# A change to a kernel

A Trainium2 kernel in Tile. Each change is traced through the code before it is run; then its result is given, and at the end why.

## The inputs

From the reference program:

~~~python
D_MODEL = 2048
BATCH = 1
SEQ = 512
DEPTH = 1
CONV_WIDTH = D_MODEL // 2
CONV_KERNEL = 31
ATTN_WIDTH = D_MODEL - CONV_WIDTH
N_HEADS = 16
HEAD_DIM = ATTN_WIDTH // N_HEADS
MIX_WIDTH = CONV_WIDTH + ATTN_WIDTH
DILATED_PATTERNS = ((128, 1), (512, 4), (2048, 16))
SPLITS = (CONV_WIDTH, CONV_WIDTH, CONV_WIDTH, ATTN_WIDTH, ATTN_WIDTH, ATTN_WIDTH, ATTN_WIDTH)
IN_WIDTH = sum(SPLITS)
SPLIT_POINTS = tuple(int(i) for i in np.cumsum(SPLITS)[:-1])
RMS_EPS = 1e-6
LN_EPS = 1e-5
MASK_VALUE = -1e30
kernel_name = "hybrid_conformer_conv_dilated_attn"
_drawn_inputs = setup_inputs
def setup_inputs(seed: int = 0) -> dict:
    key = jax.random.key(seed)
    ks = jax.random.split(key, 13)
    f32 = jnp.float32
    nrm = lambda k, shape, scale: jax.random.normal(k, shape, f32) * scale
    return {
        "x": nrm(ks[0], (BATCH, SEQ, D_MODEL), 1.0),
        "norm_g": 1.0 + nrm(ks[1], (DEPTH, D_MODEL), 0.02),
        "w_in": nrm(ks[2], (DEPTH, D_MODEL, IN_WIDTH), D_MODEL ** -0.5),
        "conv_w": nrm(ks[3], (DEPTH, CONV_KERNEL, CONV_WIDTH), CONV_KERNEL ** -0.5),
        "conv_b": nrm(ks[4], (DEPTH, CONV_WIDTH), 0.01),
        "conv_norm_g": 1.0 + nrm(ks[5], (DEPTH, CONV_WIDTH), 0.02),
        "conv_norm_b": nrm(ks[6], (DEPTH, CONV_WIDTH), 0.01),
        "conv_pw_w": nrm(ks[7], (DEPTH, CONV_WIDTH, CONV_WIDTH), CONV_WIDTH ** -0.5),
        "conv_pw_b": nrm(ks[8], (DEPTH, CONV_WIDTH), 0.01),
        "q_norm_g": 1.0 + nrm(ks[9], (DEPTH, HEAD_DIM), 0.02),
        "k_norm_g": 1.0 + nrm(ks[10], (DEPTH, HEAD_DIM), 0.02),
        "w_out": nrm(ks[11], (DEPTH, MIX_WIDTH, D_MODEL), MIX_WIDTH ** -0.5),
    }
def setup_inputs(seed=0):
    import zlib
    import numpy as np
    out = dict(_drawn_inputs(seed))
    spreads = {}
    factors = {'norm_g': 6.809,
     'conv_b': 36.335,
     'conv_norm_g': 33.959,
     'conv_norm_b': 64.0,
     'conv_pw_b': 52.396,
     'q_norm_g': 8.0,
     'k_norm_g': 8.0}
    for name, (base, spread) in spreads.items():
        noise = np.random.default_rng([zlib.crc32(name.encode()), seed]).standard_normal(out[name].shape)
        drawn = base * np.exp(spread * noise) if base else spread * noise
        out[name] = jnp.asarray(drawn.astype(out[name].dtype))
    for name, factor in factors.items():
        out[name] = (out[name] * factor).astype(out[name].dtype)
    return out
~~~

## The kernel

This version passes the check below.

~~~python
import math
from contextlib import ExitStack
import numpy as np
import concourse.bass as bass
import concourse.tile as tile
from concourse import mybir
from concourse._compat import with_exitstack
F32 = mybir.dt.float32
R32 = mybir.dt.float32r
F16 = mybir.dt.float16
I32 = mybir.dt.int32
AF = mybir.ActivationFunctionType
OP = mybir.AluOpType
AX = mybir.AxisListType
P = 128
S = 512
D = 2048
C = 1024
KC = D // P
NT = S // P
TAPS = 31
DH = 64
KP = 2
WF = 3
SLOTS = 22
LP = 5
WARM = 8
HP_SPLIT = 20
NORM_SLOT = 1
NORM_WAIT = 4
LAG_V = 4
RATES = {"conv": (2.1, 1.25), "att": (1.25, 1.1)}
RMS_EPS = 1e-6
LN_EPS = 1e-5
QK_SHIFT = 10
P_SHIFT = 14
V_SHIFT = 14
KINDS = ["vg"] * 4 + ["q", "k", "v", "bg"] * 2 + ["ag"] * 2
def count_table():
    d = 384 + np.arange(P)[:, None] - np.arange(S)[None, :]
    n = np.zeros(d.shape)
    for window, step in ((128, 1), (512, 4), (2048, 16)):
        n += (d >= 0) & (d <= window) & (d % step == 0)
    return np.where(n > 0, np.log(np.maximum(n, 1.0)), -1e30).astype(np.float32)
@with_exitstack
def layer(ctx: ExitStack, tc: tile.TileContext, xt, w1, w2, w3, g_in, conv_w, conv_b,
          ln_g, ln_b, pw_b, q_g, k_g, table, out):
    nc = tc.nc
    V, A, G, T = nc.vector, nc.scalar, nc.gpsimd, nc.tensor
    pool = lambda name, bufs, **kw: ctx.enter_context(tc.tile_pool(name=name, bufs=bufs, **kw))
    PS = bass.MemoryType.PSUM
    const = pool("const", 1)
    wf_pool = pool("wf", WF)
    wh_pool = pool("wh", 3)
    wl_pool = pool("wl", 3)
    slots = pool("slots", SLOTS)
    tmp = pool("tmp", 4)
    small = pool("small", 4)
    qk_pool = pool("qk", 3)
    v_pool = pool("v", 1)
    att = pool("att", 2)
    lin_ps = pool("lin_ps", LP, space=PS)
    s_ps = pool("s_ps", 7 - LP, space=PS)
    o_ps = pool("o_ps", 1, space=PS)
    def slot(name):
        return slots.tile([P, S], F32, name=name, tag="slot")
    def temp(name, dt=F32, shape=None):
        return tmp.tile(shape or [P, S], dt, name=name, tag="tmp")
    ones = const.tile([P, P], F32, name="ones")
    V.memset(ones, 1.0)
    gcol = const.tile([P, KC], F32, name="gcol")
    nc.scalar.dma_start(gcol, g_in)
    A.activation(small.tile([P, 1], F32, name="warm", bufs=1), ones[:, 0:1], AF.Copy)
    cw = const.tile([P, 8, TAPS], F32, name="cw")
    cb = const.tile([P, 8], F32, name="cb")
    lng = const.tile([P, 8], F32, name="lng")
    lnb = const.tile([P, 8], F32, name="lnb")
    pwb = const.tile([P, 8], F32, name="pwb")
    qg = const.tile([P, DH], F32, name="qg")
    kg = const.tile([P, DH], F32, name="kg")
    tab = const.tile([P, S], F32, name="tab")
    wz = const.tile([P, P], F16, name="wz")
    G.memset(wz, 0.0)
    wps = s_ps.tile([P, S], F32, name="ps_s")
    for _ in range(WARM):
        T.matmul(wps, wz, wz[:, None, :].to_broadcast([P, NT, P]), start=True, stop=True)
    def load_consts():
        for t, src in ((cw, conv_w), (cb, conv_b), (lng, ln_g), (lnb, ln_b), (pwb, pw_b), (tab, table)):
            nc.sync.dma_start(t, src)
        for t, src in ((qg, q_g), (kg, k_g)):
            nc.gpsimd.dma_start(t, src.partition_broadcast(P))
    half = const.tile([P, 1], F32, name="half")
    G.memset(half, -0.5)
    jp = temp("jp", I32, [P, P])
    G.iota(jp, pattern=[[1, P]], base=0, channel_multiplier=-1)
    ident = const.tile([P, P], F16, name="ident")
    V.tensor_scalar(ident, jp, 0.0, None, op0=OP.is_equal)
    gmax = const.tile([P, 1], F32, name="gmax")
    ginv = const.tile([P, 1], F32, name="ginv")
    gp = qg
    sc = const.tile([P, 1], F32, name="sc")
    nsc = const.tile([P, 1], F32, name="nsc")
    def rsqrt(ap):
        G.tensor_tensor(ap, ap, half.to_broadcast(list(ap.shape)), op=OP.pow)
    def pow2_floor(ap):
        V.tensor_scalar(ap, ap, 1e-30, None, op0=OP.max)
        V.tensor_scalar(ap.bitcast(I32), ap.bitcast(I32), 0x7F800000, None, op0=OP.bitwise_and)
    def score_consts():
        V.tensor_mul(gp, qg, kg)
        V.tensor_reduce(gmax, gp, axis=AX.X, op=OP.max, apply_absolute_value=True)
        pow2_floor(gmax)
        V.reciprocal(ginv, gmax)
        V.tensor_scalar(gp, gp, ginv, None, op0=OP.mult)
        f = 2.0 ** (-2 * QK_SHIFT) * DH ** -0.5
        V.tensor_scalar(sc, gmax, f, None, op0=OP.mult)
        V.tensor_scalar(nsc, gmax, -f, None, op0=OP.mult)
        V.tensor_scalar(tab, tab, ginv, 1.0 / f, op0=OP.mult, op1=OP.mult)
    steps = [(w1, g, p, KINDS[g]) for g in range(14) for p in range(KC // KP)]
    steps += [(w2, g, p, "pw") for g in range(2) for p in range(8 // KP)]
    steps += [(w3, g, p, "wo") for g in range(4) for p in range(KC // KP)]
    loaded, parts = {}, {}
    def load(s):
        if s < len(steps):
            w, g, p, _ = steps[s]
            t = wf_pool.tile([P, KP, S], F32, name="wf")
            if s == 0:
                for kk in range(KP):
                    nc.sync.dma_start(t[:, kk, :], w[g, :, kk, :])
            else:
                nc.sync.dma_start(t, w[g, :, p * KP:(p + 1) * KP, :])
            loaded[s] = t
    def split(s):
        if s < len(steps):
            t = loaded.pop(s)
            h = wh_pool.tile([P, KP, S], R32, name="wh")
            l = wl_pool.tile([P, KP, S], R32, name="wl")
            for c in [slice(kk, kk + 1) for kk in range(KP)] if s == 0 else [slice(0, KP)]:
                A.activation(h[:, c, :], t[:, c, :], AF.Copy)
                V.tensor_tensor(l[:, c, :], t[:, c, :], h[:, c, :].bitcast(F32), op=OP.subtract)
            parts[s] = (h, l)
    def split_rows(src, h, l):
        A.activation(h, src, AF.Copy)
        V.tensor_tensor(l, src, h.bitcast(F32), op=OP.subtract)
    big = pool("big", 2 * KC)
    def rows(name):
        return big.tile([P, S], R32, name=name, tag="big")
    hh, hl = [], []
    xacc = slot("xacc")
    xin = {}
    def fetch_x(k):
        if k < KC:
            xin[k] = slot("x")
            nc.sync.dma_start(xin[k], xt[k * P:(k + 1) * P, :])
    def split_x(k):
        if k >= KC:
            return
        x = xin.pop(k)
        h = rows(f"hh{k}")
        l = rows(f"hl{k}")
        g = gcol[:, k:k + 1]
        A.activation(h, x, AF.Copy, scale=g)
        V.scalar_tensor_tensor(l, x, g, h.bitcast(F32), op0=OP.mult, op1=OP.subtract)
        hh.append(h)
        hl.append(l)
        squares.append((k, x))
    squares = []
    def square_x():
        while squares:
            k, x = squares.pop(0)
            if k == 0:
                A.activation(xacc, x, AF.Square)
            else:
                A.activation(x, x, AF.Square)
                G.tensor_tensor(xacc, xacc, x, op=OP.add)
    rstd = const.tile([P, NT], F32, name="rstd")
    rrow = const.tile([P, S], F32, name="rrow")
    def token_rsqrt(acc, n, eps, col, row):
        pt = s_ps.tile([P, S], F32, name="ps_s")
        for t in range(NT):
            T.matmul(pt[:, 2 * t:2 * t + 2], acc[:, t * P:(t + 1) * P], ones[:, 0:2], start=True, stop=True)
        V.tensor_scalar(col, pt[:, 0:2 * NT].rearrange("p (t two) -> p t two", two=2)[:, :, 0], 1.0 / n, eps,
                        op0=OP.mult, op1=OP.add)
        rsqrt(col)
        yield
        ps = s_ps.tile([P, S], F32, name="ps_s")
        diag = temp("diag")
        for t in range(NT):
            V.tensor_scalar(diag[:, t * P:(t + 1) * P], ident, col[:, t:t + 1], None, op0=OP.mult)
        T.matmul(ps, ones, diag, start=True, stop=True)
        A.activation(row, ps, AF.Copy)
    def tri(ps, a, b, first, last):
        (ah, al), (bh, bl) = a, b
        T.matmul(ps, ah, bh, start=first, stop=False)
        T.matmul(ps, ah, bl, start=False, stop=False)
        T.matmul(ps, al, bh, start=False, stop=last)
    u, cv, bg, ag = {}, {}, {}, {}
    qs, ks, vs = {}, {}, {}
    oscale = {}
    glu = {}
    def evac_vg(g, m, ps):
        i = 2 * g + m // 2
        if m % 2 == 0:
            t = slot("u")
            V.tensor_mul(t, ps, rrow)
            u[i] = t
        else:
            t = temp("glu")
            V.tensor_mul(t, ps, rrow)
            A.activation(t, t, AF.Sigmoid)
            V.tensor_mul(u[i], u[i], t)
    def evac_gate(store, base):
        def f(m, ps):
            t = slot("gate")
            V.tensor_mul(t, ps, rrow)
            A.activation(t, t, AF.Silu)
            store[base + m] = t
        return f
    by_head = lambda t: t.rearrange("p (h d) -> p h d", d=DH)
    def evac_qk(half_i, t, ps, is_k):
        r = rstd[:, t:t + 1]
        z = slot("z")
        if is_k:
            V.scalar_tensor_tensor(by_head(z), by_head(ps), r, gp[:, None, :].to_broadcast([P, 8, DH]),
                                   op0=OP.mult, op1=OP.mult)
            sq = temp("sq")
            A.activation(sq, ps, AF.Square, scale=r)
        else:
            A.activation(z, ps, AF.Copy, scale=r)
            sq = None
        return norm_qk(half_i, t, z, sq, is_k)
    def norm_qk(half_i, t, z, sq, is_k):
        if sq is None:
            sq = temp("sq")
            A.activation(sq, z, AF.Square)
        ss = small.tile([P, 8], F32, name="ss")
        V.reduce_sum(ss, by_head(sq), axis=AX.X)
        f = 2.0 ** (-2 * QK_SHIFT)
        G.tensor_scalar(ss, ss, f / DH, f * RMS_EPS, op0=OP.mult, op1=OP.add)
        rsqrt(ss)
        for _ in range(NORM_WAIT):
            yield
        V.tensor_mul(by_head(z), by_head(z), ss[:, :, None].to_broadcast([P, 8, DH]))
        hl_t = temp("qhl", F16, [P, 8, 2 * DH])
        A.activation(hl_t[:, :, 0:DH], by_head(z), AF.Copy)
        V.tensor_tensor(hl_t[:, :, DH:], by_head(z), hl_t[:, :, 0:DH], op=OP.subtract)
        store = ks if is_k else qs
        for b in range(2):
            if t == 0:
                store[half_i, b] = qk_pool.tile([P, 4, S], F16, name="k4" if is_k else "q4")
            nc.sync.dma_start(store[half_i, b][:, :, t * P:(t + 1) * P],
                              hl_t[:, 4 * b:4 * b + 4, :].rearrange("p h d -> p (h d)"), transpose=True)
    vt = {}
    def evac_v(half_i, t, ps):
        r = rstd[:, t:t + 1]
        if t == 0:
            vt["max"] = small.tile([P, NT + 1], F32, name="vmax", bufs=2)
        mx = vt["max"]
        vt[t] = slot("vf")
        A.activation(vt[t], ps, AF.Copy, scale=r)
        V.tensor_reduce(mx[:, t:t + 1], vt[t], axis=AX.X, op=OP.max, apply_absolute_value=True)
        if t == NT - 1:
            V.reduce_max(mx[:, NT:], mx[:, :NT], axis=AX.X)
            top = small.tile([P, 1], F32, name="vtop", bufs=2)
            G.partition_all_reduce(top, mx[:, NT:], P, bass.bass_isa.ReduceOp.max)
            pow2_floor(top)
            inv = small.tile([P, 1], F32, name="vinv", bufs=2)
            V.reciprocal(inv, top)
            V.tensor_scalar(inv, inv, 2.0 ** V_SHIFT, None, op0=OP.mult)
            osc = small.tile([P, 1], F32, name="osc", bufs=2)
            V.tensor_scalar(osc, top, 2.0 ** (-V_SHIFT - P_SHIFT), None, op0=OP.mult)
            oscale[half_i] = osc
            v2 = v_pool.tile([P, NT, 8, 2 * DH], F16, name="v2")
            vs[half_i] = v2
            for i in range(NT):
                v3 = vt[i].rearrange("p (h d) -> p h d", d=DH)
                A.activation(v2[:, i, :, :DH], v3, AF.Copy, scale=inv)
                V.scalar_tensor_tensor(v2[:, i, :, DH:], v3, inv, v2[:, i, :, :DH], op0=OP.mult, op1=OP.subtract)
    def conv():
        for i0 in range(0, 8, 2):
            while i0 + 1 not in u:
                yield False
            for i in (i0, i0 + 1):
                cv[i] = slot("cv")
                V.tensor_scalar(cv[i], u[i], cw[:, i, TAPS - 1:TAPS], cb[:, i:i + 1], op0=OP.mult, op1=OP.add)
            yield True
            for j in range(TAPS - 2, -1, -1):
                d = TAPS - 1 - j
                for i in (i0, i0 + 1):
                    V.scalar_tensor_tensor(cv[i][:, d:], u[i][:, :S - d], cw[:, i, j:j + 1], cv[i][:, d:],
                                           op0=OP.mult, op1=OP.add)
                yield True
        acc = slot("lnacc")
        V.tensor_add(acc, cv[0], cv[1])
        for i in range(2, 8):
            V.tensor_add(acc, acc, cv[i])
            if i % 2:
                yield True
        mean = s_ps.tile([P, S], F32, name="ps_s")
        T.matmul(mean, ones, acc, start=True, stop=True)
        yield True
        acc2 = slot("lnacc2")
        mean_sb = temp("mean")
        A.activation(mean_sb, mean, AF.Copy, scale=1.0 / C)
        for i in range(8):
            V.tensor_sub(cv[i], cv[i], mean_sb)
            if i == 0:
                A.activation(acc2, cv[i], AF.Square)
            else:
                sq = temp("lnsq")
                A.activation(sq, cv[i], AF.Square)
                V.tensor_add(acc2, acc2, sq)
            yield True
        col = small.tile([P, NT], F32, name="lncol")
        for _ in token_rsqrt(acc2, C, LN_EPS, col, acc):
            yield True
        yield True
        for i in range(8):
            V.tensor_mul(cv[i], cv[i], acc)
            A.activation(cv[i], cv[i], AF.Silu, scale=lng[:, i:i + 1], bias=lnb[:, i:i + 1])
            yield True
    pair, swapped, turned, outs = {}, {}, {}, {}
    def qk_of(hd):
        hf, h8 = divmod(hd, 8)
        return qs[hf, h8 // 4][:, h8 % 4, :], ks[hf, h8 // 4][:, h8 % 4, :]
    def swap_keys(hd):
        k = qk_of(hd)[1]
        kb = swapped[hd] = att.tile([P, S], F16, name="kb")
        V.tensor_copy(kb[0:DH], k[DH:P])
        V.tensor_copy(kb[DH:P], k[0:DH])
    def scores(hd, i):
        q, k = qk_of(hd)
        w = P * (i + 1)
        ps = s_ps.tile([P, S], F32, name="ps_s")
        T.matmul(ps[:, :w], q[:, i * P:w], k[:, :w], start=True, stop=False)
        T.matmul(ps[:, :w], q[:, i * P:w], swapped[hd][:, :w], start=False, stop=True)
        x = att.tile([P, S], F32, name="sx")
        st = small.tile([P, 4], F32, name="st", bufs=8)
        V.tensor_tensor_reduce(x[:, :w], ps[:, :w], tab[:, S - w:], scale=1.0, scalar=-3e38, op0=OP.add,
                               op1=OP.max, accum_out=st[:, 0:1])
        V.tensor_scalar(st[:, 1:2], st[:, 0:1], nsc, None, op0=OP.mult)
        A.activation(x[:, :w], x[:, :w], AF.Exp, scale=sc, bias=st[:, 1:2], accum_out=st[:, 2:3])
        V.tensor_scalar(st[:, 2:3], st[:, 2:3], 2.0 ** -P_SHIFT, None, op0=OP.mult)
        V.reciprocal(st[:, 3:4], st[:, 2:3])
        hl_p = att.tile([P, 2 * w], F16, name=f"hl{i}", bufs=1)
        hi, lo = hl_p[:, :w], hl_p[:, w:]
        A.activation(hi, x[:, :w], AF.Copy, scale=st[:, 3:4])
        V.scalar_tensor_tensor(lo, x[:, :w], st[:, 3:4], hi, op0=OP.mult, op1=OP.subtract)
        pt = turned[hd, i] = att.tile([P, 2 * (i + 1), P], F16, name=f"pt{i}", bufs=1)
        nc.sync.dma_start(pt, hl_p, transpose=True)
    def values(hd, i):
        hf, h8 = divmod(hd, 8)
        if i == 0:
            outs[hd] = o_ps.tile([P, S], F32, name="ps_o")
        po, pt, v2 = outs[hd], turned.pop((hd, i)), vs[hf]
        for j in range(i + 1):
            for part in range(2):
                T.matmul(po[:, i * P:(i + 1) * P], v2[:, j, h8, :], pt[:, part * (i + 1) + j, :],
                         start=(j == 0 and part == 0), stop=(j == i and part == 1))
        if i < NT - 1:
            return
        a, b = (0, DH) if h8 % 2 == 0 else (DH, 0)
        if h8 % 2 == 0:
            pair["t"] = temp("opair")
        t2 = pair["t"]
        ot = temp("ot")
        A.activation(ot[a:a + DH], po[b:b + DH], AF.Copy)
        V.tensor_add(t2[a:a + DH], po[a:a + DH], ot[a:a + DH])
        if h8 % 2:
            y = bg[hd // 2]
            V.scalar_tensor_tensor(y, t2, oscale[hf], y, op0=OP.mult, op1=OP.mult)
    def attention(hf):
        tiles = [(8 * hf + h, i) for h in range(8) for i in range(NT)]
        swap_keys(8 * hf)
        for n in range(len(tiles) + LAG_V):
            if n >= LAG_V:
                values(*tiles[n - LAG_V])
            if n < len(tiles):
                hd, i = tiles[n]
                scores(hd, i)
                if i == 2 and hd % 8 < 7:
                    swap_keys(hd + 1)
            yield True
    queues = {"conv": [], "att": []}
    credit = {"conv": 0.0, "att": 0.0}
    def run(queue):
        while queues[queue]:
            ok = next(queues[queue][0], None)
            if ok is not None:
                return ok
            queues[queue].pop(0)
        return False
    def plan(s):
        acts = []
        for name in ("conv", "att"):
            if not queues[name]:
                credit[name] = 0.0
                continue
            both = queues["conv"] and queues["att"]
            credit[name] += RATES[name][1 if both else 0]
            while credit[name] >= 1:
                acts.append(name)
                credit[name] -= 1
        at = [[] for _ in range(4)]
        for n, a in enumerate(acts):
            at[n * 4 // len(acts)].append(a)
        at[NORM_SLOT].append("norm")
        return at
    rms = []
    norms, active = [], []
    def run_norms():
        if norms:
            active.append(norms.pop(0))
        for n in list(active):
            if next(n, n) is n:
                active.remove(n)
    groups = {}
    yh, yl, uh, ul = {}, {}, {}, {}
    def matmuls(s):
        acts = plan(s)
        w, g, p, kind = steps[s]
        wh, wl = parts.pop(s)
        last_p = {"pw": 8, "wo": KC}.get(kind, KC) // KP - 1
        if p == 0:
            groups[kind, g] = [lin_ps.tile([P, S], F32, name="ps_l") for _ in range(4)]
        banks = groups[kind, g]
        token_major = kind in ("q", "k", "v")
        for m in range(4):
            ms = slice(m * P, (m + 1) * P)
            for kk in range(KP):
                k = p * KP + kk
                first, last = k == 0, p == last_p and kk == KP - 1
                wt = (wh[:, kk, :], wl[:, kk, :])
                if token_major:
                    tri(banks[m], (hh[k][:, ms], hl[k][:, ms]), wt, first, last)
                else:
                    act = {"pw": (uh, ul), "wo": (yh, yl)}.get(kind, (hh, hl))
                    tri(banks[m], (wt[0][:, ms], wt[1][:, ms]), (act[0][k], act[1][k]), first, last)
            if m == 0 and s == 6:
                rms.append(token_rsqrt(xacc, D, RMS_EPS, rstd, rrow))
                next(rms[0])
            if m == 0 and s == 7:
                for _ in rms[0]:
                    pass
                score_consts()
            if p == last_p:
                evac(kind, g, m, banks[m])
            for a in acts[m]:
                run_norms() if a == "norm" else run(a)
    def evac(kind, g, m, ps):
        if kind == "vg":
            evac_vg(g, m, ps)
        elif kind == "bg":
            evac_gate(bg, 4 * int(g >= 8))(m, ps)
        elif kind == "ag":
            evac_gate(ag, 4 * (g - 12))(m, ps)
        elif kind in "qk":
            norms.append(evac_qk(int(g >= 8), m, ps, kind == "k"))
        elif kind == "v":
            evac_v(int(g >= 8), m, ps)
        elif kind == "pw":
            i = 4 * g + m
            t = temp("ya")
            V.scalar_tensor_tensor(t, ps, pwb[:, i:i + 1], ag[i], op0=OP.add, op1=OP.mult)
            yh[i] = rows(f"yh{i}")
            yl[i] = rows(f"yl{i}")
            split_rows(t, yh[i], yl[i])
        else:
            i = 4 * g + m
            t = temp("res")
            nc.sync.dma_start(t, xt[i * P:(i + 1) * P, :])
            cuts = (0, S) if i < KC - 1 else (0, S // 2, S)
            for a, b in zip(cuts, cuts[1:]):
                V.tensor_add(t[:, a:b], t[:, a:b], ps[:, a:b])
                (nc.scalar if a else nc.sync).dma_start(out[i * P:(i + 1) * P, a:b], t[:, a:b])
    fetch_x(0)
    load(0)
    for k in range(1, 4):
        fetch_x(k)
    split_x(0)
    split(0)
    load(1)
    split_x(1)
    for s in range(2, WF + 1):
        load(s)
    split(1)
    for s, (w, g, p, kind) in enumerate(steps):
        if s < 8:
            fetch_x(2 * s + 4)
            fetch_x(2 * s + 5)
        load(s + 1 + WF)
        if s < 8:
            split_x(2 * s + 2)
            split_x(2 * s + 3)
        with tc.high_priority(HP_SPLIT):
            split(s + 2)
        if s < 8:
            square_x()
            if s == 2:
                load_consts()
        if kind == "pw" and g == 0 and p == 0:
            for i in range(8):
                uh[i] = rows(f"uh{i}")
                ul[i] = rows(f"ul{i}")
                split_rows(cv[i], uh[i], ul[i])
        if kind == "wo" and g == 0 and p == 0:
            while run("conv") or run("att"):
                pass
            for i in range(8):
                yh[8 + i] = rows(f"yh{8 + i}")
                yl[8 + i] = rows(f"yl{8 + i}")
                split_rows(bg[i], yh[8 + i], yl[8 + i])
        matmuls(s)
        if (kind, p) == ("vg", 7) and g == 0:
            queues["conv"].append(conv())
        if (kind, p) == ("v", 7):
            queues["att"].append(attention(int(g >= 8)))
_INS = ["xt", "w1", "w2", "w3", "g_in", "conv_w", "conv_b", "ln_g", "ln_b", "pw_b", "q_g", "k_g", "table"]
def kernel(x, norm_g, w_in, conv_w, conv_b, conv_norm_g, conv_norm_b, conv_pw_w, conv_pw_b,
           q_norm_g, k_norm_g, w_out):
    import concourse.bacc as bacc
    from concourse.bass_utils import run_bass_kernel_spmd
    c = np.ascontiguousarray
    cols = lambda v, n: c(np.asarray(v).reshape(n, P).T)
    wi = np.asarray(w_in)[0]
    seg = [wi[:, i * C:(i + 1) * C] for i in range(7)]
    val, glu, a_gate, q, k, v, b_gate = seg
    lo, hi = slice(0, S), slice(S, C)
    order = []
    for g in range(4):
        a, b = slice(256 * g, 256 * g + P), slice(256 * g + P, 256 * g + 256)
        order.append(np.concatenate([val[:, a], glu[:, a], val[:, b], glu[:, b]], axis=1))
    order += [q[:, lo], k[:, lo], v[:, lo], b_gate[:, lo], q[:, hi], k[:, hi], v[:, hi], b_gate[:, hi],
              a_gate[:, lo], a_gate[:, hi]]
    tiled = lambda ws: c(np.stack([w.reshape(-1, P, S).transpose(1, 0, 2) for w in ws]))
    halves = lambda w, n: [w[:, i * S:(i + 1) * S] for i in range(n)]
    arrays = {
        "xt": c(np.asarray(x)[0].T),
        "w1": tiled(order),
        "w2": tiled(halves(np.asarray(conv_pw_w)[0], 2)),
        "w3": tiled(halves(np.asarray(w_out)[0], 4)),
        "g_in": cols(norm_g, KC),
        "conv_w": c(np.asarray(conv_w)[0].reshape(TAPS, 8, P).transpose(2, 1, 0)),
        "conv_b": cols(conv_b, 8),
        "ln_g": cols(conv_norm_g, 8),
        "ln_b": cols(conv_norm_b, 8),
        "pw_b": cols(conv_pw_b, 8),
        "q_g": c(np.asarray(q_norm_g)[0]),
        "k_g": c(np.asarray(k_norm_g)[0]),
        "table": count_table(),
    }
    nc = bacc.Bacc("TRN2", target_bir_lowering=False, num_devices=1)
    args = [nc.dram_tensor(f"{n}_dram", arrays[n].shape, F32, kind="ExternalInput").ap() for n in _INS]
    args.append(nc.dram_tensor("out_dram", (D, S), F32, kind="ExternalOutput").ap())
    with tile.TileContext(nc) as tc:
        layer(tc, *args)
    r = run_bass_kernel_spmd(nc, [{f"{n}_dram": arrays[n] for n in _INS}], core_ids=[0])
    return c(np.asarray(r.results[0]["out_dram"]).T)[None]
~~~

## The check

Each version is built for the chip and then run in the instruction-level simulator with its race detector on. The run must end, and the outputs must be finite and agree with the reference within bounds. A version can fail by a data race, a semaphore race, a deadlock, NaN or inf, wrong values, a read of memory that it has not written, or a refusal by the build. The simulator fills memory that was never written with NaN and refuses most reads of bytes that still belong to an earlier tile. Tile gives a tile its slot at its first write; tiles of one tag take their slots in the order in which the code first writes them, while other ready work may be reordered; a deadlock over slots is found when the kernel is built. The race detector takes semaphore waits and drains, with what follows from them, as order. Queue order serves between TensorE's matmuls and transposes, except in the row-tile case below; on another engine it does not order a compute instruction's write after an earlier compute instruction's read, whatever the distance. It also counts as data races, when nothing orders them, two engines on one PSUM bank and 32-partition quadrant, reads included; two matmuls from different row tiles of one tiling mode into one bank and quadrant; and two Pool instructions in which different Q7 cores both read or both write the same 16 partitions, the cores being counted from each operand's start partition. A wait on an engine's compute instruction covers its earlier compute instructions. Most reads of SBUF or PSUM bytes last written under another tensor's name are refused, padding included.

## Change 1, to the kernel above

~~~diff
--- before.py
+++ after.py
@@ -8,6 +8,7 @@
 F32 = mybir.dt.float32
 R32 = mybir.dt.float32r
 F16 = mybir.dt.float16
+BF16 = mybir.dt.bfloat16
 I32 = mybir.dt.int32
 AF = mybir.ActivationFunctionType
 OP = mybir.AluOpType
@@ -21,21 +22,29 @@
 TAPS = 31
 DH = 64
 KP = 2
-WF = 3
-SLOTS = 22
+RING = 11
+LL = 12
+LS = 10
+FIRST = 2
+SLOTS = 38
 LP = 5
 WARM = 8
 HP_SPLIT = 20
 NORM_SLOT = 1
 NORM_WAIT = 4
 LAG_V = 4
-RATES = {"conv": (2.1, 1.25), "att": (1.25, 1.1)}
+RATES = {"conv": (2.0, 1.5), "att": (1.3, 0.65)}
 RMS_EPS = 1e-6
 LN_EPS = 1e-5
 QK_SHIFT = 10
 P_SHIFT = 14
 V_SHIFT = 14
-KINDS = ["vg"] * 4 + ["q", "k", "v", "bg"] * 2 + ["ag"] * 2
+X_SHIFT = 9
+TOP = 2.0 ** 15
+GROUPS = [("vg", 0), ("vg", 1), ("vg", 2), ("vg", 3), ("q", 0), ("k", 0), ("v", 0), ("q", 1), ("k", 1), ("v", 1),
+          ("ag", 0), ("ag", 1), ("pw", 0), ("pw", 1), ("bg", 0), ("bg", 1)]
+GROUPS += [("wa", g) for g in range(4)] + [("wb", g) for g in range(4)]
+IN_W1 = [g for g in GROUPS if g[0] in ("vg", "q", "k", "v", "ag", "bg")]
 def count_table():
     d = 384 + np.arange(P)[:, None] - np.arange(S)[None, :]
     n = np.zeros(d.shape)
@@ -50,20 +59,20 @@
     pool = lambda name, bufs, **kw: ctx.enter_context(tc.tile_pool(name=name, bufs=bufs, **kw))
     PS = bass.MemoryType.PSUM
     const = pool("const", 1)
-    wf_pool = pool("wf", WF)
-    wh_pool = pool("wh", 3)
-    wl_pool = pool("wl", 3)
+    wf_pool = pool("wf", RING)
+    part_pool = pool("parts", 5)
     slots = pool("slots", SLOTS)
     tmp = pool("tmp", 4)
     small = pool("small", 4)
-    qk_pool = pool("qk", 3)
-    v_pool = pool("v", 1)
+    wide = pool("wide", 8)
     att = pool("att", 2)
     lin_ps = pool("lin_ps", LP, space=PS)
     s_ps = pool("s_ps", 7 - LP, space=PS)
     o_ps = pool("o_ps", 1, space=PS)
     def slot(name):
         return slots.tile([P, S], F32, name=name, tag="slot")
+    def wide_tile(name, shape, dt):
+        return wide.tile(shape, dt, name=name, tag="wide")
     def temp(name, dt=F32, shape=None):
         return tmp.tile(shape or [P, S], dt, name=name, tag="tmp")
     ones = const.tile([P, P], F32, name="ones")
@@ -115,13 +124,69 @@
         V.tensor_scalar(sc, gmax, f, None, op0=OP.mult)
         V.tensor_scalar(nsc, gmax, -f, None, op0=OP.mult)
         V.tensor_scalar(tab, tab, ginv, 1.0 / f, op0=OP.mult, op1=OP.mult)
-    steps = [(w1, g, p, KINDS[g]) for g in range(14) for p in range(KC // KP)]
-    steps += [(w2, g, p, "pw") for g in range(2) for p in range(8 // KP)]
-    steps += [(w3, g, p, "wo") for g in range(4) for p in range(KC // KP)]
+    junk = const.tile([P, KP * S], BF16, name="junk")
+    def row_squares(src, acc, n):
+        A.activation(junk[:, :n], src, AF.Square, accum_out=acc)
+    def bound_scale(name, bound):
+        top = small.tile([P, 1], F32, name="top")
+        G.partition_all_reduce(top, bound, P, bass.bass_isa.ReduceOp.max)
+        scale = small.tile([P, 1], F32, name=f"{name}s")
+        inv = small.tile([P, 1], F32, name=f"{name}i")
+        V.tensor_scalar(top, top, 1e-30, None, op0=OP.max)
+        V.reciprocal(scale, top)
+        V.tensor_scalar(scale, scale, TOP, None, op0=OP.mult)
+        pow2_floor(scale)
+        V.reciprocal(inv, scale)
+        return scale, inv
+    def square_scale(name, sums):
+        top = small.tile([P, 1], F32, name="top2")
+        V.reduce_max(top, sums, axis=AX.X)
+        G.partition_all_reduce(top, top, P, bass.bass_isa.ReduceOp.max)
+        G.tensor_scalar(top, top, 1e-30, None, op0=OP.max)
+        rsqrt(top)
+        scale = small.tile([P, 1], F32, name=f"{name}s")
+        inv = small.tile([P, 1], F32, name=f"{name}i")
+        V.tensor_scalar(scale, top, TOP, None, op0=OP.mult)
+        pow2_floor(scale)
+        V.reciprocal(inv, scale)
+        return scale, inv
+    gs = const.tile([P, KC], F32, name="gs")
+    xinv = const.tile([P, 1], F32, name="xinv")
+    def x_consts():
+        top = small.tile([P, 1], F32, name="gtop")
+        V.tensor_reduce(top, gcol, axis=AX.X, op=OP.max, apply_absolute_value=True)
+        G.partition_all_reduce(top, top, P, bass.bass_isa.ReduceOp.max)
+        pow2_floor(top)
+        V.tensor_scalar(xinv, top, 2.0 ** -X_SHIFT, None, op0=OP.mult)
+        inv = small.tile([P, 1], F32, name="ginvx")
+        V.reciprocal(inv, xinv)
+        V.tensor_scalar(gs, gcol, inv, None, op0=OP.mult)
+    uscale = {}
+    def u_consts():
+        a, b = (small.tile([P, 1], F32, name=n) for n in ("lmax", "bmax"))
+        V.tensor_reduce(a, lng, axis=AX.X, op=OP.max, apply_absolute_value=True)
+        V.tensor_reduce(b, lnb, axis=AX.X, op=OP.max, apply_absolute_value=True)
+        V.scalar_tensor_tensor(a, a, 33.0, b, op0=OP.mult, op1=OP.add)
+        uscale["s"], uscale["i"] = bound_scale("u", a)
+    steps = []
+    for kind, g in GROUPS:
+        if kind == "pw":
+            steps += [(w2, g, p, kind, g) for p in range(8 // KP)]
+        elif kind in ("wa", "wb"):
+            steps += [(w3, g, p + (4 if kind == "wb" else 0), kind, g) for p in range(4)]
+        else:
+            steps += [(w1, IN_W1.index((kind, g)), p, kind, g) for p in range(KC // KP)]
+    pieces = {}
+    for s, (_, _, _, kind, g) in enumerate(steps):
+        pieces.setdefault((kind, g), []).append(s)
     loaded, parts = {}, {}
-    def load(s):
+    sums, wscale = {}, {}
+    n_loaded = [0]
+    def load():
+        s = n_loaded[0]
+        n_loaded[0] += 1
         if s < len(steps):
-            w, g, p, _ = steps[s]
+            w, g, p = steps[s][:3]
             t = wf_pool.tile([P, KP, S], F32, name="wf")
             if s == 0:
                 for kk in range(KP):
@@ -129,21 +194,41 @@
             else:
                 nc.sync.dma_start(t, w[g, :, p * KP:(p + 1) * KP, :])
             loaded[s] = t
+    def exact(s):
+        return steps[s][3:] in GROUPS[:FIRST]
+    def measure(s):
+        if s >= len(steps) or exact(s):
+            return
+        group = steps[s][3:]
+        mine = pieces[group]
+        j = mine.index(s)
+        if j == 0:
+            sums[group] = small.tile([P, len(mine)], F32, name="wsum")
+        row_squares(loaded[s].rearrange("p k n -> p (k n)"), sums[group][:, j:j + 1], KP * S)
+        if s == mine[-1]:
+            wscale[group] = square_scale("w", sums.pop(group))
     def split(s):
-        if s < len(steps):
-            t = loaded.pop(s)
-            h = wh_pool.tile([P, KP, S], R32, name="wh")
-            l = wl_pool.tile([P, KP, S], R32, name="wl")
+        if s >= len(steps):
+            return
+        t = loaded.pop(s)
+        if exact(s):
+            h = part_pool.tile([P, KP, S], R32, name="wh", tag="part")
+            l = part_pool.tile([P, KP, S], R32, name="wl", tag="part")
             for c in [slice(kk, kk + 1) for kk in range(KP)] if s == 0 else [slice(0, KP)]:
                 A.activation(h[:, c, :], t[:, c, :], AF.Copy)
                 V.tensor_tensor(l[:, c, :], t[:, c, :], h[:, c, :].bitcast(F32), op=OP.subtract)
             parts[s] = (h, l)
-    def split_rows(src, h, l):
-        A.activation(h, src, AF.Copy)
-        V.tensor_tensor(l, src, h.bitcast(F32), op=OP.subtract)
-    big = pool("big", 2 * KC)
-    def rows(name):
-        return big.tile([P, S], R32, name=name, tag="big")
+        else:
+            hl_w = part_pool.tile([P, 2, KP, S], F16, name="w16", tag="part")
+            scale = wscale[steps[s][3:]][0]
+            A.activation(hl_w[:, 0], t, AF.Copy, scale=scale)
+            V.scalar_tensor_tensor(hl_w[:, 1], t, scale, hl_w[:, 0], op0=OP.mult, op1=OP.subtract)
+            parts[s] = (hl_w[:, 0], hl_w[:, 1])
+    def split16(src, scale, name):
+        t = slots.tile([P, 2, S], F16, name=name, tag="slot")
+        A.activation(t[:, 0, :], src, AF.Copy, scale=scale)
+        V.scalar_tensor_tensor(t[:, 1, :], src, scale, t[:, 0, :], op0=OP.mult, op1=OP.subtract)
+        return t[:, 0, :], t[:, 1, :]
     hh, hl = [], []
     xacc = slot("xacc")
     xin = {}
@@ -155,23 +240,36 @@
         if k >= KC:
             return
         x = xin.pop(k)
-        h = rows(f"hh{k}")
-        l = rows(f"hl{k}")
+        if k % 2:
+            t = wide_tile("xr", [P, 2, S], R32)
+            h, l = t[:, 0, :], t[:, 1, :]
+        else:
+            h, l = (slots.tile([P, S], R32, name=n, tag="slot") for n in ("hh", "hl"))
         g = gcol[:, k:k + 1]
         A.activation(h, x, AF.Copy, scale=g)
         V.scalar_tensor_tensor(l, x, g, h.bitcast(F32), op0=OP.mult, op1=OP.subtract)
         hh.append(h)
         hl.append(l)
         squares.append((k, x))
-    squares = []
+    squares, xraw, x16 = [], {}, {}
     def square_x():
         while squares:
             k, x = squares.pop(0)
+            xraw[k] = x
             if k == 0:
                 A.activation(xacc, x, AF.Square)
             else:
-                A.activation(x, x, AF.Square)
-                G.tensor_tensor(xacc, xacc, x, op=OP.add)
+                t = temp("xsq")
+                A.activation(t, x, AF.Square)
+                G.tensor_tensor(xacc, xacc, t, op=OP.add)
+    def norm_x(k):
+        if k < KC:
+            t = temp("xn")
+            V.scalar_tensor_tensor(t, xraw.pop(k), gs[:, k:k + 1], rrow, op0=OP.mult, op1=OP.mult)
+            n = slots.tile([P, 2, S], F16, name="x16", tag="slot")
+            A.activation(n[:, 0, :], t, AF.Copy)
+            V.tensor_tensor(n[:, 1, :], t, n[:, 0, :], op=OP.subtract)
+            x16[k] = (n[:, 0, :], n[:, 1, :])
     rstd = const.tile([P, NT], F32, name="rstd")
     rrow = const.tile([P, S], F32, name="rrow")
     def token_rsqrt(acc, n, eps, col, row):
@@ -197,27 +295,36 @@
     qs, ks, vs = {}, {}, {}
     oscale = {}
     glu = {}
+    escale = {}
+    def evac_scale(group):
+        if group not in escale:
+            other = {"pw": uscale.get("i"), "wa": yscale.get("a"), "wb": yscale.get("b")}.get(group[0], xinv)
+            e = escale[group] = small.tile([P, 1], F32, name="esc")
+            V.tensor_tensor(e, wscale[group][1], other, op=OP.mult)
+        return escale[group]
     def evac_vg(g, m, ps):
         i = 2 * g + m // 2
         if m % 2 == 0:
-            t = slot("u")
-            V.tensor_mul(t, ps, rrow)
-            u[i] = t
+            t = glu[i] = temp("glu")
+            if g < FIRST:
+                V.tensor_mul(t, ps, rrow)
+                A.activation(t, t, AF.Sigmoid)
+            else:
+                A.activation(t, ps, AF.Sigmoid, scale=evac_scale(("vg", g)))
         else:
-            t = temp("glu")
-            V.tensor_mul(t, ps, rrow)
-            A.activation(t, t, AF.Sigmoid)
-            V.tensor_mul(u[i], u[i], t)
-    def evac_gate(store, base):
-        def f(m, ps):
-            t = slot("gate")
-            V.tensor_mul(t, ps, rrow)
-            A.activation(t, t, AF.Silu)
-            store[base + m] = t
-        return f
+            t = u[i] = slot("u")
+            if g < FIRST:
+                V.tensor_mul(t, ps, rrow)
+                V.tensor_mul(t, t, glu.pop(i))
+            else:
+                V.scalar_tensor_tensor(t, ps, evac_scale(("vg", g)), glu.pop(i), op0=OP.mult, op1=OP.mult)
+    def evac_gate(store, group, m, ps):
+        t = slot("gate")
+        A.activation(t, ps, AF.Silu, scale=evac_scale(group))
+        store[4 * group[1] + m] = t
     by_head = lambda t: t.rearrange("p (h d) -> p h d", d=DH)
     def evac_qk(half_i, t, ps, is_k):
-        r = rstd[:, t:t + 1]
+        r = evac_scale(("k" if is_k else "q", half_i))
         z = slot("z")
         if is_k:
             V.scalar_tensor_tensor(by_head(z), by_head(ps), r, gp[:, None, :].to_broadcast([P, 8, DH]),
@@ -246,12 +353,12 @@
         store = ks if is_k else qs
         for b in range(2):
             if t == 0:
-                store[half_i, b] = qk_pool.tile([P, 4, S], F16, name="k4" if is_k else "q4")
+                store[half_i, b] = wide_tile("k4" if is_k else "q4", [P, 4, S], F16)
             nc.sync.dma_start(store[half_i, b][:, :, t * P:(t + 1) * P],
                               hl_t[:, 4 * b:4 * b + 4, :].rearrange("p h d -> p (h d)"), transpose=True)
     vt = {}
     def evac_v(half_i, t, ps):
-        r = rstd[:, t:t + 1]
+        r = evac_scale(("v", half_i))
         if t == 0:
             vt["max"] = small.tile([P, NT + 1], F32, name="vmax", bufs=2)
         mx = vt["max"]
@@ -269,12 +376,12 @@
             osc = small.tile([P, 1], F32, name="osc", bufs=2)
             V.tensor_scalar(osc, top, 2.0 ** (-V_SHIFT - P_SHIFT), None, op0=OP.mult)
             oscale[half_i] = osc
-            v2 = v_pool.tile([P, NT, 8, 2 * DH], F16, name="v2")
-            vs[half_i] = v2
+            v2 = vs[half_i] = [wide_tile("v2", [P, 2, 8, 2 * DH], F16) for _ in range(NT // 2)]
             for i in range(NT):
                 v3 = vt[i].rearrange("p (h d) -> p h d", d=DH)
-                A.activation(v2[:, i, :, :DH], v3, AF.Copy, scale=inv)
-                V.scalar_tensor_tensor(v2[:, i, :, DH:], v3, inv, v2[:, i, :, :DH], op0=OP.mult, op1=OP.subtract)
+                to = v2[i // 2][:, i % 2]
+                A.activation(to[:, :, :DH], v3, AF.Copy, scale=inv)
+                V.scalar_tensor_tensor(to[:, :, DH:], v3, inv, to[:, :, :DH], op0=OP.mult, op1=OP.subtract)
     def conv():
         for i0 in range(0, 8, 2):
             while i0 + 1 not in u:
@@ -319,6 +426,25 @@
             A.activation(cv[i], cv[i], AF.Silu, scale=lng[:, i:i + 1], bias=lnb[:, i:i + 1])
             yield True
     pair, swapped, turned, outs = {}, {}, {}, {}
+    ob, ysum, yscale = {}, {}, {}
+    yf = {"a": {}, "b": {}}
+    y16, u16 = {}, {}
+    def put_y(part, i, y):
+        if part not in ysum:
+            ysum[part] = small.tile([P, 8], F32, name=f"ysum{part}", bufs=1)
+        row_squares(y, ysum[part][:, i:i + 1], S)
+        yf[part][i] = y
+        if len(yf[part]) == 8:
+            s8 = small.tile([P, 1], F32, name=f"y8{part}", bufs=1)
+            V.reduce_max(s8, ysum[part], axis=AX.X)
+            yscale[part + "s"], yscale[part] = square_scale(f"y{part}", s8)
+            for k in range(8):
+                y16[k + (8 if part == "b" else 0)] = split16(yf[part].pop(k), yscale[part + "s"], "y16")
+    def gate_o(i):
+        if i in ob and i in bg:
+            y = bg.pop(i)
+            V.scalar_tensor_tensor(y, ob.pop(i), oscale[i // 4], y, op0=OP.mult, op1=OP.mult)
+            put_y("b", i, y)
     def qk_of(hd):
         hf, h8 = divmod(hd, 8)
         return qs[hf, h8 // 4][:, h8 % 4, :], ks[hf, h8 // 4][:, h8 % 4, :]
@@ -354,20 +480,20 @@
         po, pt, v2 = outs[hd], turned.pop((hd, i)), vs[hf]
         for j in range(i + 1):
             for part in range(2):
-                T.matmul(po[:, i * P:(i + 1) * P], v2[:, j, h8, :], pt[:, part * (i + 1) + j, :],
+                T.matmul(po[:, i * P:(i + 1) * P], v2[j // 2][:, j % 2, h8, :], pt[:, part * (i + 1) + j, :],
                          start=(j == 0 and part == 0), stop=(j == i and part == 1))
         if i < NT - 1:
             return
         a, b = (0, DH) if h8 % 2 == 0 else (DH, 0)
         if h8 % 2 == 0:
-            pair["t"] = temp("opair")
+            pair["t"] = slot("opair")
         t2 = pair["t"]
         ot = temp("ot")
         A.activation(ot[a:a + DH], po[b:b + DH], AF.Copy)
         V.tensor_add(t2[a:a + DH], po[a:a + DH], ot[a:a + DH])
         if h8 % 2:
-            y = bg[hd // 2]
-            V.scalar_tensor_tensor(y, t2, oscale[hf], y, op0=OP.mult, op1=OP.mult)
+            ob[hd // 2] = t2
+            gate_o(hd // 2)
     def attention(hf):
         tiles = [(8 * hf + h, i) for h in range(8) for i in range(NT)]
         swap_keys(8 * hf)
@@ -413,107 +539,119 @@
         for n in list(active):
             if next(n, n) is n:
                 active.remove(n)
-    groups = {}
-    yh, yl, uh, ul = {}, {}, {}, {}
+    groups, res = {}, {}
     def matmuls(s):
         acts = plan(s)
-        w, g, p, kind = steps[s]
-        wh, wl = parts.pop(s)
-        last_p = {"pw": 8, "wo": KC}.get(kind, KC) // KP - 1
-        if p == 0:
-            groups[kind, g] = [lin_ps.tile([P, S], F32, name="ps_l") for _ in range(4)]
-        banks = groups[kind, g]
-        token_major = kind in ("q", "k", "v")
+        kind, g = group = steps[s][3:]
+        j = pieces[group].index(s)
+        wt = parts.pop(s)
+        last_j = len(pieces[group]) - 1
+        if j == 0:
+            groups[group] = [lin_ps.tile([P, S], F32, name="ps_l") for _ in range(4)]
+        banks = groups[group]
         for m in range(4):
             ms = slice(m * P, (m + 1) * P)
             for kk in range(KP):
-                k = p * KP + kk
-                first, last = k == 0, p == last_p and kk == KP - 1
-                wt = (wh[:, kk, :], wl[:, kk, :])
-                if token_major:
-                    tri(banks[m], (hh[k][:, ms], hl[k][:, ms]), wt, first, last)
+                k = j * KP + kk
+                first, last = k == 0, j == last_j and kk == KP - 1
+                if kind == "pw":
+                    act = u16[k]
+                elif kind in ("wa", "wb"):
+                    act = y16[k + (8 if kind == "wb" else 0)]
                 else:
-                    act = {"pw": (uh, ul), "wo": (yh, yl)}.get(kind, (hh, hl))
-                    tri(banks[m], (wt[0][:, ms], wt[1][:, ms]), (act[0][k], act[1][k]), first, last)
-            if m == 0 and s == 6:
+                    act = (hh[k], hl[k]) if exact(s) else x16[k]
+                if kind in ("q", "k", "v"):
+                    tri(banks[m], (act[0][:, ms], act[1][:, ms]), (wt[0][:, kk, :], wt[1][:, kk, :]), first, last)
+                else:
+                    tri(banks[m], (wt[0][:, kk, ms], wt[1][:, kk, ms]), act, first, last)
+            if s == 7 and m == 0:
                 rms.append(token_rsqrt(xacc, D, RMS_EPS, rstd, rrow))
                 next(rms[0])
-            if m == 0 and s == 7:
+            if s == 7 and m == 2:
                 for _ in rms[0]:
                     pass
                 score_consts()
-            if p == last_p:
-                evac(kind, g, m, banks[m])
+                x_consts()
+                u_consts()
+            if j == last_j:
+                evac(group, m, banks[m])
             for a in acts[m]:
                 run_norms() if a == "norm" else run(a)
-    def evac(kind, g, m, ps):
+    def evac(group, m, ps):
+        kind, g = group
+        i = 4 * g + m
         if kind == "vg":
             evac_vg(g, m, ps)
         elif kind == "bg":
-            evac_gate(bg, 4 * int(g >= 8))(m, ps)
+            evac_gate(bg, group, m, ps)
+            gate_o(i)
         elif kind == "ag":
-            evac_gate(ag, 4 * (g - 12))(m, ps)
+            evac_gate(ag, group, m, ps)
         elif kind in "qk":
-            norms.append(evac_qk(int(g >= 8), m, ps, kind == "k"))
+            norms.append(evac_qk(g, m, ps, kind == "k"))
         elif kind == "v":
-            evac_v(int(g >= 8), m, ps)
+            evac_v(g, m, ps)
         elif kind == "pw":
-            i = 4 * g + m
             t = temp("ya")
-            V.scalar_tensor_tensor(t, ps, pwb[:, i:i + 1], ag[i], op0=OP.add, op1=OP.mult)
-            yh[i] = rows(f"yh{i}")
-            yl[i] = rows(f"yl{i}")
-            split_rows(t, yh[i], yl[i])
+            A.activation(t, ps, AF.Identity, scale=evac_scale(group), bias=pwb[:, i:i + 1])
+            y = ag.pop(i)
+            V.tensor_mul(y, y, t)
+            put_y("a", i, y)
+        elif kind == "wa":
+            t = res[i] = slot("res")
+            nc.sync.dma_start(t, xt[i * P:(i + 1) * P, :])
+            V.scalar_tensor_tensor(t, ps, evac_scale(group), t, op0=OP.mult, op1=OP.add)
         else:
-            i = 4 * g + m
-            t = temp("res")
-            nc.sync.dma_start(t, xt[i * P:(i + 1) * P, :])
+            t = res.pop(i)
+            e = evac_scale(group)
             cuts = (0, S) if i < KC - 1 else (0, S // 2, S)
             for a, b in zip(cuts, cuts[1:]):
-                V.tensor_add(t[:, a:b], t[:, a:b], ps[:, a:b])
+                V.scalar_tensor_tensor(t[:, a:b], ps[:, a:b], e, t[:, a:b], op0=OP.mult, op1=OP.add)
                 (nc.scalar if a else nc.sync).dma_start(out[i * P:(i + 1) * P, a:b], t[:, a:b])
     fetch_x(0)
-    load(0)
+    load()
     for k in range(1, 4):
         fetch_x(k)
     split_x(0)
     split(0)
-    load(1)
+    load()
     split_x(1)
-    for s in range(2, WF + 1):
-        load(s)
+    while n_loaded[0] < 4:
+        load()
     split(1)
-    for s, (w, g, p, kind) in enumerate(steps):
+    for s in range(len(steps)):
+        kind, g = group = steps[s][3:]
         if s < 8:
             fetch_x(2 * s + 4)
             fetch_x(2 * s + 5)
-        load(s + 1 + WF)
+        while n_loaded[0] <= min(s + LL, 2 * s + 5):
+            load()
         if s < 8:
             split_x(2 * s + 2)
             split_x(2 * s + 3)
         with tc.high_priority(HP_SPLIT):
             split(s + 2)
+        measure(s + LS)
         if s < 8:
             square_x()
             if s == 2:
                 load_consts()
-        if kind == "pw" and g == 0 and p == 0:
-            for i in range(8):
-                uh[i] = rows(f"uh{i}")
-                ul[i] = rows(f"ul{i}")
-                split_rows(cv[i], uh[i], ul[i])
-        if kind == "wo" and g == 0 and p == 0:
-            while run("conv") or run("att"):
+        elif s < 16:
+            norm_x(2 * s - 16)
+            norm_x(2 * s - 15)
+        if group == ("pw", 0) and 0 not in u16:
+            while run("conv"):
                 pass
             for i in range(8):
-                yh[8 + i] = rows(f"yh{8 + i}")
-                yl[8 + i] = rows(f"yl{8 + i}")
-                split_rows(bg[i], yh[8 + i], yl[8 + i])
+                u16[i] = split16(cv[i], uscale["s"], "u16")
+        if group == ("wb", 0):
+            while run("att"):
+                pass
         matmuls(s)
-        if (kind, p) == ("vg", 7) and g == 0:
+        if s == 7:
             queues["conv"].append(conv())
-        if (kind, p) == ("v", 7):
-            queues["att"].append(attention(int(g >= 8)))
+        if kind == "v" and s == pieces[group][-1]:
+            queues["att"].append(attention(g))
 _INS = ["xt", "w1", "w2", "w3", "g_in", "conv_w", "conv_b", "ln_g", "ln_b", "pw_b", "q_g", "k_g", "table"]
 def kernel(x, norm_g, w_in, conv_w, conv_b, conv_norm_g, conv_norm_b, conv_pw_w, conv_pw_b,
            q_norm_g, k_norm_g, w_out):
@@ -528,9 +666,9 @@
     order = []
     for g in range(4):
         a, b = slice(256 * g, 256 * g + P), slice(256 * g + P, 256 * g + 256)
-        order.append(np.concatenate([val[:, a], glu[:, a], val[:, b], glu[:, b]], axis=1))
-    order += [q[:, lo], k[:, lo], v[:, lo], b_gate[:, lo], q[:, hi], k[:, hi], v[:, hi], b_gate[:, hi],
-              a_gate[:, lo], a_gate[:, hi]]
+        order.append(np.concatenate([glu[:, a], val[:, a], glu[:, b], val[:, b]], axis=1))
+    of = {"q": q, "k": k, "v": v, "ag": a_gate, "bg": b_gate}
+    order += [of[kind][:, (lo, hi)[g]] for kind, g in IN_W1 if kind != "vg"]
     tiled = lambda ws: c(np.stack([w.reshape(-1, P, S).transpose(1, 0, 2) for w in ws]))
     halves = lambda w, n: [w[:, i * S:(i + 1) * S] for i in range(n)]
     arrays = {
~~~

### Trace

1. Hunks in order.
- Constants: `BF16`; `WF`=3 becomes `RING`=11, `LL`=12, `LS`=10, `FIRST`=2; `SLOTS` goes from 22 to 38; new `RATES` and `GROUPS`.
- Pools: `wh`/`wl` become `parts` (5 × 4 KiB); `qk`, `v` and `big` go; `wide` (8 × 4 KiB) arrives.
- New consts `junk`, `gs`, `xinv`; helpers `row_squares`, `bound_scale`, `square_scale`, `x_consts`, `u_consts`.
- `steps` is rebuilt from `GROUPS`, with `pieces` mapping each group to its step numbers.
- `load()` now counts itself; `measure` is new; `split` has an exact R32 form and an F16 form; `split16` replaces `split_rows`.
- `split_x` puts hi/lo in `slot` or `wide`; `square_x` keeps x; `norm_x` makes `x16`.
- Evacuations use `evac_scale`; in `vg` the glu columns come first, then the values.
- `v2` becomes two `wide` tiles; `put_y` and `gate_o` are new; `opair` moves to `slot`.
- `matmuls`: the RMS work moves from s=6/s=7 to s=7 m=0 and s=7 m=2.
- `wo` becomes `wa` and `wb`, with `res` tiles between them.
- Main loop: new load, measure and `norm_x` schedule. Host: column order.

2. SBUF space, in bytes per partition, small tiles padded to 32.
- The fixed pools are wf 45056, parts 20480, slots 77824, tmp 8192, wide 32768 and att 16384 (kb 2048, sx 4096, hl 5120, pt 5120). They total 200704.
- Const: the old set is ones 512, gcol 64, cw 992, four vectors 128, qg and kg 512, tab 2048, wz 256, half 32, ident 256, four scalars 128, rstd 32 and rrow 2048, so 7008. With junk 2048, gs 64 and xinv 32 it is 9152.
- Small: eighteen tags of four (top, us, ui, top2, ws, wi, yas, yai, ybs, ybi, gtop, ginvx, lmax, bmax, wsum, esc, ss, lncol) take 2304. st is 256, the four two-buffer tags 256, and warm plus four single tiles 160, so 2976.
- The sum is 212832. The Trainium skill's SBUF page gives about 208 KiB usable on trn2, which is 212992. It fits.

3. Load ring. At s=0 the limit is min(12, 5), so steps 0 to 5 are loaded. At s=6 the limit is min(18, 17), so step 17 is loaded, and `measure(16)` finds `loaded[16]`. In the middle, at s=40, loads reach 52 while `split(42)` has not yet run: 42 to 52 are 11 tiles, equal to `RING`. At the end `if s < len(steps)` and `if s >= len(steps) or exact(s): return` stop both. Closed.

4. Does `parts` with 5 buffers lock in the exact phase? At s, steps s and s+1 hold four tiles. `wh` of s+2 takes the fifth, and `wl` of s+2 needs a tile released by `matmuls(s)`. Those matmuls read parts written in earlier steps and x rows split before them, so nothing they read needs `wl` of s+2. From step 16 each step takes one tile. No cycle.

5. `slot` count.
- At s=7: x 16, even hi/lo 16, xacc 1, u 2, giving 35.
- At s=15: x16 16, hi/lo 2 (k=14, the other even ones having had their last read in vg 1), u0, u1, cv0, cv1, u2, u3, giving 24. By then conv has made about 16 of the first pair's 31 turns, so cv2 is not asked for.
- At s=96: x16 16, cv 8, ag 8 and about 4 opairs, giving 36, with each `u16` freeing one cv.
- In `wa`: y16 8, the b rows 8, res up to 16 and a few opairs, which is below 38.
- `wide`: eight xr tiles leave after s=15, before q4 is written at s=39 or later. Closed.

6. The moved RMS block. The new lines are `if s == 7 and m == 0:` with `rms.append(token_rsqrt(xacc, D, RMS_EPS, rstd, rrow))` and `next(rms[0])`, then `if s == 7 and m == 2:` with `for _ in rms[0]: pass`. `token_rsqrt` runs up to its `yield` on the first `next`: it writes `pt` and `col`, which is `rstd`. The row comes after the yield, in `A.activation(row, ps, AF.Copy)`. So `rrow` is first written at s=7, m=2.

7. Who reads `rrow` first? `pieces[("vg", 0)]` is [0, ..., 7], since `w1` groups have KC // KP = 8 steps. At s=7, j=7 and last_j=7, so `evac(group, m, banks[m])` runs for every m of that step.
- m=0: the matmuls, `next(rms[0])`, then `evac_vg(0, 0, ps)`. With `m % 2 == 0` and `g < FIRST` it issues `V.tensor_mul(t, ps, rrow)`.
- m=1: the odd branch issues `V.tensor_mul(t, ps, rrow)` into u[0].
- m=2: only now does the generator finish and write `rrow`, before this m's evacuation.

8. Might another line write `rrow` earlier? It is created by `const.tile([P, S], F32, name="rrow")`. The other uses are the `norm_x` read from s=8, the `evac_vg` reads and the argument to `token_rsqrt`. `load_consts` does not list it. `conv` passes `acc` as its row. No earlier writer exists.

9. Could reordering save it? The two multiplies precede the write in the trace, so the dependency recorded is write after read: the activation must follow them. Tile derives order from program order and does not turn the later write into their producer. The version before had s==6 m==0 and s==7 m==0, both ahead of the s=7 evacuation. The read of unwritten bytes is therefore certain on every schedule. Had it been let through, NaN would enter `glu[0]` and u[0].

10. Remaining places, briefly.
- `x_consts` and `u_consts` run at s=7 m=2. `gs` is read from s=8 and `xinv` from the first non-exact evacuation at s=23, so both are written in time.
- `evac_scale` looks up `wscale`, set by `measure` ten steps ahead. For vg 2 the last measured step is 23, at s=13.
- `exact(s)` compares `steps[s][3:]`, a (kind, g) tuple, with `GROUPS[:2]`. It matches.
- `u16` follows the drain of `run("conv")`; `y16` for `wb` follows `run("att")` with all gates present after s=119.
- The F16 operands are paired F16 with F16 and the R32 ones R32 with R32, because `exact(s)` selects both.
- `junk` is written by ScalarE alone.

11. Forecast. Space and the `slot` peak are tight but close. The deciding place is the read of `rrow` by the m=0 and m=1 evacuations of step 7, before its only write at m=2. It is unconditional and early. Its nature is a read of memory never written, ahead of any NaN it would carry into u[0].

Verdict before the run: it reads memory that it has not written, or goes out of bounds (chance of passing: 3 in 100).

### Result

The version read memory that it had not written, or went out of bounds.

~~~text
RuntimeError: Attempt to read data for sbuf tensor rrow_128 (id: 30) accessed memory that's uninitialized
~~~

## Trying a fix

Steps 6 and 7 of the trace found this fault: the tensor `rrow_128` in the message is the `rrow` tile that they discuss. A repair must write it ahead of the m=0 evacuation of s=7; finishing `rms[0]` at m=0, where it starts, does so.

~~~diff
--- before.py
+++ after.py
@@ -568,5 +568,5 @@
                 rms.append(token_rsqrt(xacc, D, RMS_EPS, rstd, rrow))
                 next(rms[0])
-            if s == 7 and m == 2:
+            if s == 7 and m == 0:
                 for _ in rms[0]:
                     pass
~~~

At s=7 all squares are in `xacc` since s=6, so both halves of `token_rsqrt` can run at m=0, and `rrow` is written before every multiply that reads it. The constants come earlier too, but their sources are loaded from s=2. No tile is added, so space and slot counts stay. The first fault may have hidden another: the in-place `G.partition_all_reduce(top, top, ...)` or the F16 scales could still fail, which is less likely. Chance of passing: 84 in 100.

The patched version passed the check.

The run confirms that writing `rrow` ahead of the m=0 evacuation cures the fault; the patched version was not run on a chip. The feared second fault did not show in this check. The forecast's "their sources are loaded from s=2" is false for `gcol`, which is loaded before step 0. The patch no longer places the m=1 and m=2 matmuls of step 7 between the two halves of `token_rsqrt`.

## Why change 1 failed

The rule comes from how Tile records dependencies, in the order of the code: a buffer's producer must be traced before its reader, since a write traced later only becomes a write after that read and supplies nothing to it. Before the change, the generator was finished ahead of the first evacuation of step 7, which protected both multiplies.

A chip would be harmed: the code has no earlier writer of `rrow`, so `glu[0]` and `u[0]` would be scaled by whatever bytes lay there (not run).

The trace in hindsight. The forecast was right, and steps 6 to 9 decided it. Recounted: 200704 + 9152 + 2976 = 212832 bytes against about 208 KiB; steps 42 to 52 make 11 ring tiles; 16 + 16 + 1 + 2 = 35 slots at s=7 and 16 + 2 + 6 = 24 at s=15. The pass of the patched version, whose pools, ring and slot counts are unchanged, settles the doubts over space, ring and slots. The trace named no second fault, and none showed.

To carry over. When writes are moved to a later point in the code, as when a generator's completion moves to a later block of an unrolled loop, check each buffer that they write against its first reader, in trace order.
